# High halves of weight chunks 8 to 15 are brought in by casting DMAs on the GpSimd queue instead of a ScalarE copy

A Trainium2 kernel in raw Bass, reviewed for correctness before it was run.

## The reference

~~~python
import math
import jax, jax.numpy as jnp
from jax import lax
import numpy as np
D_MODEL = 1024
BATCH = 1
SEQ = 512
DEPTH = 1
EPS = 1e-6
CONV_CH = 512
CONV_K = 31
N_HEADS = 8
HEAD_DIM = 64
ATT_W = N_HEADS * HEAD_DIM
N_IDX_HEADS = 4
IDX_DIM = 64
TOPK_MAX = 256
Q_BLOCK = 128
NUM_BUCKETS = 32
MAX_DISTANCE = 128
SSM_HEADS = 8
SSM_HEAD_DIM = 64
SSM_INNER = SSM_HEADS * SSM_HEAD_DIM
SSM_GROUPS = 2
SSM_STATE = 128
SSM_CONV_K = 4
SSM_XBC = SSM_INNER + 2 * SSM_GROUPS * SSM_STATE
CHUNK = 128
D_MIX = CONV_CH + ATT_W + SSM_INNER
COL_SIZES = [CONV_CH, CONV_CH,
             ATT_W, ATT_W, ATT_W,
             N_IDX_HEADS * IDX_DIM, IDX_DIM, N_IDX_HEADS,
             SSM_INNER, SSM_XBC, SSM_HEADS]
SPLITS = [int(v) for v in np.cumsum(COL_SIZES)[:-1]]
D_IN = int(sum(COL_SIZES))
D_FF = 2816
FFN_CONV_K = 3
kernel_name = "hybrid_conv_dsa_ssd_block"
def rms_norm(x, g):
    xf = x.astype(jnp.float32)
    y = xf * lax.rsqrt(jnp.mean(xf * xf, axis=-1, keepdims=True) + EPS)
    return (y * g.astype(jnp.float32)).astype(x.dtype)
def layer_norm(x, g, b):
    xf = x.astype(jnp.float32)
    mu = jnp.mean(xf, axis=-1, keepdims=True)
    var = jnp.mean(jnp.square(xf - mu), axis=-1, keepdims=True)
    y = (xf - mu) * lax.rsqrt(var + EPS)
    return (y * g.astype(jnp.float32) + b.astype(jnp.float32)).astype(x.dtype)
def causal_dwconv(u, w, b):
    k_w, c = w.shape
    y = lax.conv_general_dilated(
        u, w[:, None, :].astype(u.dtype), window_strides=(1,), padding=[(k_w - 1, 0)],
        dimension_numbers=("NWC", "WIO", "NWC"), feature_group_count=c)
    return y + b.astype(u.dtype)
def t5_bucket(rel):
    n = jnp.maximum(rel, 0)
    max_exact = NUM_BUCKETS // 2
    nf = jnp.maximum(n, 1).astype(jnp.float32)
    large = max_exact + (jnp.log(nf / max_exact) / math.log(MAX_DISTANCE / max_exact)
                         * (NUM_BUCKETS - max_exact)).astype(jnp.int32)
    large = jnp.minimum(large, NUM_BUCKETS - 1)
    return jnp.where(n < max_exact, n, large)
def sparse_attention(q, k, v, iq, ik, iw, rel_bias):
    bsz, s_len = q.shape[0], q.shape[1]
    topk = min(TOPK_MAX, s_len // 4)
    n_blocks = s_len // Q_BLOCK
    s_pos = jnp.arange(s_len)
    def block(i):
        q0 = i * Q_BLOCK
        qb = lax.dynamic_slice_in_dim(q, q0, Q_BLOCK, 1)
        iqb = lax.dynamic_slice_in_dim(iq, q0, Q_BLOCK, 1)
        iwb = lax.dynamic_slice_in_dim(iw, q0, Q_BLOCK, 1)
        t_pos = q0 + jnp.arange(Q_BLOCK)
        dots = jnp.einsum("bqhd,bsd->bqsh", iqb, ik) * (IDX_DIM ** -0.5)
        score = jnp.einsum("bqsh,bqh->bqs", jax.nn.relu(dots), iwb) * (N_IDX_HEADS ** -0.5)
        causal = s_pos[None, :] <= t_pos[:, None]
        score = jnp.where(causal[None], score.astype(jnp.float32), -jnp.inf)
        _, idx = lax.top_k(score, topk)
        kg = jax.vmap(lambda kk, ii: kk[ii])(k, idx)
        vg = jax.vmap(lambda vv, ii: vv[ii])(v, idx)
        logits = jnp.einsum("bqhd,bqkhd->bqhk", qb, kg).astype(jnp.float32) * (HEAD_DIM ** -0.5)
        rel = t_pos[None, :, None] - idx
        bias = rel_bias[t5_bucket(rel)].astype(jnp.float32)
        logits = logits + jnp.transpose(bias, (0, 1, 3, 2))
        logits = jnp.where((rel >= 0)[:, :, None, :], logits, -jnp.inf)
        p = jax.nn.softmax(logits, axis=-1).astype(v.dtype)
        return jnp.einsum("bqhk,bqkhd->bqhd", p, vg)
    out = lax.map(block, jnp.arange(n_blocks))
    return jnp.transpose(out, (1, 0, 2, 3, 4)).reshape(bsz, s_len, ATT_W)
def ssd_scan(xh, dt, a, bm, cm):
    bsz, s_len, n_h, p_dim = xh.shape
    n_c = s_len // CHUNK
    rep = n_h // SSM_GROUPS
    bh = jnp.repeat(bm, rep, axis=2).reshape(bsz, n_c, CHUNK, n_h, SSM_STATE)
    ch = jnp.repeat(cm, rep, axis=2).reshape(bsz, n_c, CHUNK, n_h, SSM_STATE)
    xd = (xh.astype(jnp.float32) * dt[..., None]).reshape(bsz, n_c, CHUNK, n_h, p_dim)
    cs = jnp.cumsum((dt * a).reshape(bsz, n_c, CHUNK, n_h), axis=2)
    seg = cs[:, :, :, None, :] - cs[:, :, None, :, :]
    tri = jnp.tril(jnp.ones((CHUNK, CHUNK), dtype=bool))
    decay_ls = jnp.exp(jnp.where(tri[None, None, :, :, None], seg, -jnp.inf))
    scores = jnp.einsum("bclhn,bcshn->bclsh", ch, bh).astype(jnp.float32) * decay_ls
    y_diag = jnp.einsum("bclsh,bcshp->bclhp", scores, xd)
    decay_end = jnp.exp(cs[:, :, -1:, :] - cs)
    states = jnp.einsum("bclhn,bclh,bclhp->bchpn", bh.astype(jnp.float32), decay_end, xd)
    chunk_decay = jnp.exp(cs[:, :, -1, :])
    def step(h, inp):
        st, dec = inp
        return h * dec[:, :, None, None] + st, h
    h0 = jnp.zeros((bsz, n_h, p_dim, SSM_STATE), jnp.float32)
    _, prev = lax.scan(step, h0, (jnp.moveaxis(states, 1, 0), jnp.moveaxis(chunk_decay, 1, 0)))
    prev = jnp.moveaxis(prev, 0, 1)
    y_off = jnp.einsum("bclhn,bchpn,bclh->bclhp", ch.astype(jnp.float32), prev, jnp.exp(cs))
    return (y_diag + y_off).reshape(bsz, s_len, n_h, p_dim)
def setup_inputs(seed: int = 0) -> dict:
    key = jax.random.key(seed)
    ks = jax.random.split(key, 24)
    f32 = jnp.float32
    nrm = lambda k, shape, scale: jax.random.normal(k, shape, f32) * scale
    gain = lambda k, shape: 1.0 + 0.05 * jax.random.normal(k, shape, f32)
    dt0 = jnp.exp(jax.random.uniform(ks[14], (DEPTH, SSM_HEADS), f32, math.log(1e-3), math.log(1e-1)))
    return {
        "x": jax.random.normal(ks[0], (BATCH, SEQ, D_MODEL), f32),
        "rel_bias": nrm(ks[1], (NUM_BUCKETS, N_HEADS), 0.1),
        "norm_mix_g": gain(ks[2], (DEPTH, D_MODEL)),
        "w_in": nrm(ks[3], (DEPTH, D_MODEL, D_IN), D_MODEL ** -0.5),
        "conv_dw_w": nrm(ks[4], (DEPTH, CONV_K, CONV_CH), CONV_K ** -0.5),
        "conv_dw_b": nrm(ks[5], (DEPTH, CONV_CH), 0.02),
        "conv_ln_g": gain(ks[6], (DEPTH, CONV_CH)),
        "conv_ln_b": nrm(ks[7], (DEPTH, CONV_CH), 0.02),
        "q_norm_g": gain(ks[8], (DEPTH, HEAD_DIM)),
        "k_norm_g": gain(ks[9], (DEPTH, HEAD_DIM)),
        "ssm_conv_w": nrm(ks[10], (DEPTH, SSM_CONV_K, SSM_XBC), SSM_CONV_K ** -0.5),
        "ssm_conv_b": nrm(ks[11], (DEPTH, SSM_XBC), 0.02),
        "dt_bias": dt0 + jnp.log(-jnp.expm1(-dt0)),
        "a_log": jnp.log(jax.random.uniform(ks[12], (DEPTH, SSM_HEADS), f32, 1.0, 16.0)),
        "d_skip": gain(ks[13], (DEPTH, SSM_HEADS)),
        "ssm_norm_g": gain(ks[15], (DEPTH, SSM_INNER)),
        "w_out": nrm(ks[16], (DEPTH, D_MIX, D_MODEL), D_MIX ** -0.5),
        "norm_ffn_g": gain(ks[17], (DEPTH, D_MODEL)),
        "w_up": nrm(ks[18], (DEPTH, D_MODEL, 2 * D_FF), D_MODEL ** -0.5),
        "ffn_conv_w": nrm(ks[19], (DEPTH, FFN_CONV_K, 2 * D_FF), FFN_CONV_K ** -0.5),
        "ffn_conv_b": nrm(ks[20], (DEPTH, 2 * D_FF), 0.02),
        "w_down": nrm(ks[21], (DEPTH, D_FF, D_MODEL), D_FF ** -0.5),
    }
def reference(x, rel_bias, norm_mix_g, w_in, conv_dw_w, conv_dw_b, conv_ln_g, conv_ln_b,
              q_norm_g, k_norm_g, ssm_conv_w, ssm_conv_b, dt_bias, a_log, d_skip, ssm_norm_g,
              w_out, norm_ffn_g, w_up, ffn_conv_w, ffn_conv_b, w_down):
    bsz, s_len, _ = x.shape
    for i in range(DEPTH):
        h = rms_norm(x, norm_mix_g[i])
        proj = h @ w_in[i]
        ca, cg, q, k, v, iq, ik, iw, z, xbc, dt = jnp.split(proj, SPLITS, axis=-1)
        u = ca * jax.nn.sigmoid(cg)
        u = causal_dwconv(u, conv_dw_w[i], conv_dw_b[i])
        u = jax.nn.silu(layer_norm(u, conv_ln_g[i], conv_ln_b[i]))
        qh = rms_norm(q.reshape(bsz, s_len, N_HEADS, HEAD_DIM), q_norm_g[i])
        kh = rms_norm(k.reshape(bsz, s_len, N_HEADS, HEAD_DIM), k_norm_g[i])
        vh = v.reshape(bsz, s_len, N_HEADS, HEAD_DIM)
        att = sparse_attention(qh, kh, vh,
                               iq.reshape(bsz, s_len, N_IDX_HEADS, IDX_DIM), ik, iw, rel_bias)
        xbc = jax.nn.silu(causal_dwconv(xbc, ssm_conv_w[i], ssm_conv_b[i]))
        xs, bm, cm = jnp.split(xbc, [SSM_INNER, SSM_INNER + SSM_GROUPS * SSM_STATE], axis=-1)
        xs_h = xs.reshape(bsz, s_len, SSM_HEADS, SSM_HEAD_DIM)
        dtf = jax.nn.softplus(dt.astype(jnp.float32) + dt_bias[i].astype(jnp.float32))
        a = -jnp.exp(a_log[i].astype(jnp.float32))
        y = ssd_scan(xs_h, dtf, a,
                     bm.reshape(bsz, s_len, SSM_GROUPS, SSM_STATE),
                     cm.reshape(bsz, s_len, SSM_GROUPS, SSM_STATE))
        y = (y + d_skip[i].astype(jnp.float32)[:, None] * xs_h.astype(jnp.float32)).astype(x.dtype)
        y = rms_norm(y.reshape(bsz, s_len, SSM_INNER) * jax.nn.silu(z), ssm_norm_g[i])
        x = x + jnp.concatenate([u, att, y], axis=-1) @ w_out[i]
        h = rms_norm(x, norm_ffn_g[i])
        f = causal_dwconv(h @ w_up[i], ffn_conv_w[i], ffn_conv_b[i])
        fa, fg = jnp.split(f, 2, axis=-1)
        x = x + (jax.nn.silu(fg) * fa) @ w_down[i]
    return x
_drawn_inputs = setup_inputs
def setup_inputs(seed=0):
    import zlib
    import numpy as np
    out = dict(_drawn_inputs(seed))
    spreads = {}
    factors = {'rel_bias': 7.377,
     'conv_dw_b': 4.379,
     'conv_ln_g': 2.891,
     'conv_ln_b': 8.0,
     'q_norm_g': 8.0,
     'k_norm_g': 8.0,
     'ssm_conv_b': 3.871,
     'd_skip': 4.747,
     'ffn_conv_b': 4.471}
    for name, (base, spread) in spreads.items():
        noise = np.random.default_rng([zlib.crc32(name.encode()), seed]).standard_normal(out[name].shape)
        drawn = base * np.exp(spread * noise) if base else spread * noise
        out[name] = __import__('jax').numpy.asarray(drawn.astype(out[name].dtype))
    for name, factor in factors.items():
        out[name] = (out[name] * factor).astype(out[name].dtype)
    return out
~~~

## The kernel before

This version passed the check below.

Parts that the change does not touch are left out, as marked.

~~~python
from contextlib import ExitStack
import numpy as np
import concourse.bass as bass
from concourse import mybir
ALU = mybir.AluOpType
ACT = mybir.ActivationFunctionType
AX_X = mybir.AxisListType.X
F32 = mybir.dt.float32
F32R = mybir.dt.float32r
BF16 = mybir.dt.bfloat16
P = 128
SEQ, DM = 512, 1024
NT = SEQ // P
KD = DM // P
EPS = 1e-6
CONV_CH, CONV_K = 512, 31
NH, HD = 8, 64
NPAIR = NH // 2
NIH, ID = 4, 64
TOPK = 128
NBUCKET, MAXDIST = 32, 128
SH, SP_, SG, SK = 8, 64, 2, 4
D_FF, FK = 2816, 3
NF = D_FF // P
COLS = np.cumsum([0, CONV_CH, CONV_CH, 512, 512, 512, NIH * ID, ID, NIH, 512, 1024, SH])
C_CA, C_CG, C_Q, C_K, C_V, C_IQ, C_IK, C_IW, C_Z, C_XBC, C_DT = [int(v) for v in COLS[:-1]]
MASKED = -3.0e38
TAKEN = -3.3e38
NG = 640
R_CB, R_LG, R_LB, R_SW, R_SB, R_FB = 0, 4, 8, 12, 44, 52
R_QG, R_KG = 96, 97
N_ROW0 = 98
R_CW = N_ROW0
R_FW = R_CW + CONV_K * 4
N_PRM = R_FW + FK * 2 * NF
MIX_TILE = {"att": 4, "conv": 0, "ssm": 8}
CHUNKS = [("conv", 0), ("iq", 0), ("conv", 1)]
for what in "qkv":
    CHUNKS += [(what, 0), (what, 1)]
CHUNKS += [("conv", 2), ("conv", 3)] + [("xbc", j) for j in range(4)] + [("z", 0), ("z", 1)]
CHUNKS += [("out", (g, half)) for g in MIX_TILE for half in range(2)]
UP0 = len(CHUNKS)
NP2 = NF // 2
CHUNKS += [("up", j // 2 + NP2 * (j % 2)) for j in range(NF)]
DN0 = len(CHUNKS)
ND = 2 * NP2
NRAW, NHI, NPART, AHEAD = 4, 3, 5, 4
NSLOT = 2
PE_MASK = LOGIT = SEGACT = True
UNIT_AT = [0, 1, 2, 3, 4, 6, 7, 9, 11, 13, 15, 17, 19, 21, 23, 25]
BF_CONSTS = 3
def bucket_onehot():
# ... lines 53 to 55 left out
    large = half + (np.log(nf / np.float32(half)) / np.float32(np.log(MAXDIST / half))
                    * np.float32(NBUCKET - half)).astype(np.int32)
    b = np.where(n < half, n, np.minimum(large, NBUCKET - 1))
    return (np.arange(NBUCKET)[:, None] == b[None, :]).astype(np.float32)
FILL = {6: "aa", 7: "aaa", 8: "aaa", 10: "1121", 11: "1212", 12: "31213", 14: "2131",
        15: "21321", 16: "23112", 18: "31", 19: "23", 20: "121", 22: "31213", 23: "21a3",
        24: "21123a1", 25: "2", 26: "3", 27: "12", 28: "13", 30: "a213", 31: "12a13",
        32: "21321a", 33: "123", 34: "123", 35: "a121", 36: "32a3", 38: "232a", 39: "3223a",
        40: "2323", 42: "a232", 43: "a33a3", 44: "3a3a", 46: "3d3", 47: "d", 48: "addd",
        50: "add", 51: "a", 52: "ddda", 54: "ddd", 55: "a", 56: "ddda", 58: "ddd", 59: "ad",
        60: "dadd", 62: "dadd", 63: "dddd", 64: "d"}
POOL_SLOTS = {1: {15: 1, 16: 2, 21: 2, 22: 1, 23: 2, 24: 2, 29: 2, 30: 2, 31: 1, 32: 2, 33: 2,
                  34: 1, 35: 2, 36: 1, 37: 2, 38: 2, 39: 1, 40: 2, 41: 1},
              2: {43: 1, 44: 2, 45: 1, 46: 2, 47: 2, 48: 1, 49: 2, 50: 1, 51: 2, 52: 2, 53: 1,
                  54: 2, 55: 1, 56: 2, 57: 2, 58: 1, 59: 2, 60: 2, 61: 1, 62: 1}}
LN_SLOTS = (67, 67, 68, 68)
LNT_SLOTS = (70, 70, 71, 71)
CLO_SLOTS = (71, 71, 72, 72)
LATE_LO = CHUNKS.index(("out", ("att", 1)))
SSD_SLOTS = (68, 72, 76, 80)
DW_POOL = (1, 2)
POOL_COLS = 640
POOL_LO = []
def turn_banks(b):
    return 1 if 2 * P * (b + 1) <= 512 else 2
def make_plan():
    slots = [[("mg", n // 4, n % 4)] for n in range(4 * UP0)]
    front = [[] for _ in slots]
    def put(n, *steps):
        slots[n] += steps
    fill = [[] for _ in slots]
    for c in range(1, UP0 + 1):
        fill[4 * c - 4].append(("hi", c))
        fill[4 * c - (2 if c == LATE_LO else 3 if c < UP0 else 4)].append(("lo", c))
    streams = {str(b): iter([(k, b, r) for r in range(TOPK // 8) for k in ("topmax", "topmark")]
                            + [("sel", b)]) for b in (1, 2, 3)}
    for j in range(4):
        streams["abcd"[j]] = iter([("dw", j, i) for i in range(CONV_K)])
    def spread(steps, a, b):
        for i, st_ in enumerate(steps):
            fill[a + i * (b - a + 1) // len(steps)].append(st_)
    at = {c: 4 * n for n, c in enumerate(CHUNKS[:UP0])}
    put(2, ("prm",))
    put(3, ("ev", "cg", 0), ("ev", "ca", 0), ("small",), ("ev", "ik", 0))
    put(4, ("iwT",), ("dt", 0))
    put(5, ("dt", 1))
    put(6, ("ev", "iq", 0), ("dt", 2))
    put(8, ("ev", "iq", 1))
    for n, b, hs in ((8, 1, (0, 1, 2, 3)), (9, 2, (0, 1, 2, 3)), (10, 3, (0, 1)), (11, 3, (2, 3))):
        put(n, *[("idx", b, h) for h in hs])
    put(1, ("gtab",))
    for w, what in enumerate("qk"):
        n = at[(what, 1)]
        for t in range(NT):
# ... lines 110 to 130 left out
    for j in range(4):
        n = at[("conv", j)]
        if j:
            put(n + 2, ("ev", "cg", j))
            put(n + 4, ("ev", "ca", j))
        fill[n + 5].append(("glu", j))
    for j, counts in POOL_SLOTS.items():
        at_ = [n for n, k in counts.items() for _ in range(k)]
        for i, n in enumerate(at_):
            fill[n].append(("dw", j, i))
            if i:
# ... lines 142 to 150 left out
    for m in range(8):
        n = at[("xbc", 0)] + 2 * m + 2
        put(n, ("xbase", m))
        put(n + 1, *[("xtap", m, i) for i in range(1, SK)])
# ... lines 155 to 160 left out
    put(at[("z", 1)] + 6, ("siluz",))
    for t, n in enumerate(SSD_SLOTS):
        put(n, ("csr", t))
        front[n + 1].append(("seg", t))
# ... lines 165 to 175 left out
    for c in range(at[("out", ("att", 0))], 4 * UP0 - 1):
        (g, half), t = CHUNKS[c // 4][1], c % 4
        put(c + 1, ("wo", g, half, t))
    last = 4 * UP0 - 1
    put(last - 2, ("sq2", 0, 1))
    put(last - 1, ("norm2", 0), ("sq2", 1, 1), ("h2", 0), ("h2", 1))
    put(last, ("norm2", 1), ("sq2", 2, 1), ("h2ev", 0))
    return [step for parts in zip(front, slots, fill) for part in parts for step in part] + [
        ("norm2", 2), ("h2", 2), ("h2ev", 1), ("wo", "ssm", 1, NT - 1), ("up0", 0, 0),
        ("sq2", NT - 1, 1), ("norm2", 3), ("h2", 3), ("h2ev", 2), ("up0", 0, 1), ("h2ev", 3),
        ("up0", 1, 0), ("up0", 1, 1)]
PLAN = [("sqx", 0), ("norm", 0), ("sqx", 1), ("sqx", 2), ("norm", 1), ("sqx", 3), ("norm", 2),
        ("norm", 3), ("hTev", 0), ("hTev", 1), ("hi", 0), ("hTev", 2), ("hTev", 3), ("hTlo", 0),
        ("hTlo", 1), ("hTlo", 2), ("hTlo", 3), ("lo", 0), ("wsplit",)] + make_plan()
HT_LAST = ("hT", NT - 1, 1)
# ... lines 191 to 270 left out
HIGH = []
# ... lines 272 to 279 left out
FFN_BANK = [(len(ACC) + i) % 4 for i in range(4)]
ROUND0 = [(len(ACC) + i) // 4 for i in range(4)]
RING = {}
# ... lines 283 to 285 left out
PAIR_BANK = [(7, 4), (5, 6), tuple(FFN_BANK[0:2]), tuple(FFN_BANK[2:4])]
FIRST = (("m6", 1, 0), ("m2", 0, 2), ("m4", 2, 3), ("m1", 3, 1))
SECOND = (("m5", 2, 0), ("m3", 0, 2), ("m7", 1, 1))
DRAINS = [(len(ACC) + 3 - b) // 4 for b in range(4)]
DRAINS += [sum(RING[g][2] == b for g in AUX) for b in (4, 5, 6)] + [len(OUT)]
def build(nc, x, rel_bias, norm_mix_g, w_in, conv_dw_w, conv_dw_b, conv_ln_g, conv_ln_b, q_norm_g,
# ... lines 292 to 295 left out
    gdram = nc.dram_tensor("distance_table", (NH, NG), F32, kind="Internal").ap()
    wsums = nc.dram_tensor("weight_sums", (NP2 * P, 2560), F32, kind="Internal").ap()
    with ExitStack() as ctx:
# ... lines 299 to 310 left out
        K = 1024
# ... lines 312 to 334 left out
        gm_row = at("gm_row", [P, DM], F32, r3)
        ws_raw = at("small_raw", [P, KD, ID + 12], F32, r4)
        ws_hi = at("small_hi", [P, KD, ID + 12], F32R, r4 + 4608)
        ws_lo = at("small_lo", [P, KD, ID + 12], F32R, r4 + 9216)
        oneh = at("onehot_sb", [NBUCKET, NG], F32, r5)
        relb = at("relb", [NBUCKET, NH], F32, r5 + 2560)
# ... lines 341 to 395 left out
        draw = [wraw[:, DN0 % 2, :], at("down_raw1", [P, 2048], F32, mix0 + 76 * K)[:, :],
                wraw[:, 1 - DN0 % 2, :], at("down_raw3", [P, 2048], F32, h0)[:, :]]
        dhi = [whi[:, DN0 % 2, :], whi[:, 1 - DN0 % 2, :],
               at("down_hi2", [P, 2048], F32R, h0 + 8 * K)[:, :]]
        dlo = [wlo[:, DN0 % 2, :], wlo[:, 1 - DN0 % 2, :],
               at("down_lo2", [P, 2048], F32R, h0 + 16 * K)[:, :]]
        assert max(top[0], ffn + 16 * K) <= nc.sbuf_usable_end
        MIX = {"att": (att_hi, att_lo), "conv": (conv_hi, conv_lo), "ssm": (ssm_hi, ssm_lo)}
        free = [0]
        def col(n):
            free[0] += n
            return st[:, free[0] - n:free[0]]
        ssq, rstd = col(NT), col(NT)
        half_neg = col(32)
# ... lines 410 to 417 left out
        ncs = col(32)
        yss, yrs = col(NT), col(NT)
        bn6 = col(6)
        mv = col(2 * NT).rearrange("p (t c) -> p t c", c=2)
        lnr = col(NT)
        ssq2, rstd2 = col(2 * NT).rearrange("p (t h) -> p t h", h=2), col(NT)
        warm = col(2)
        assert free[0] <= 832
        bank = [ctx.enter_context(nc.psum_tensor(f"bank{b}", [P, 512], F32)) for b in range(8)]
        def sem(name):
            return ctx.enter_context(nc.semaphore(name))
        s_x = [sem(f"x_landed{t}") for t in range(NT)]
        s_const, s_rows, s_small, s_hbc, s_oneh = (
            sem(n) for n in ("consts_made", "rows_landed", "small_landed",
                             "head_params_landed", "onehot_landed"))
        s_gout, s_trev, s_x2, s_yout, s_gm, s_gf = (
            sem(n) for n in ("gtable_stored", "trev_landed", "x2_landed", "y_stored",
                             "gm_row_landed", "gf_row_landed"))
        w_landed = [sem(f"w_landed{n}") for n in range(NSLOT)]
        w_hi_ready, w_lo_ready = sem("w_hi_ready"), sem("w_lo_ready")
        pool_lo_ready = sem("pool_lo_ready")
        ws_hi_ready, ws_lo_ready = sem("ws_hi_ready"), sem("ws_lo_ready")
        acc_step, aux_done, out_done = sem("acc_step"), sem("aux_done"), sem("out_done")
        drained = [sem(f"drained{b}") for b in range(8)]
        dve_step, act_step, pool_step = sem("dve_step"), sem("act_step"), sem("pool_step")
        hi_evac = sem("hi_evac")
        ssq_ready, ms_ready, rstd_ready = sem("ssq_ready"), sem("ms_ready"), sem("rstd_ready")
        xn_ready = sem("xn_ready")
        sig_ready, glu_ready = sem("sig_ready"), sem("glu_ready")
        top_step = {b: sem(f"top_step{b}") for b in (1, 2, 3)}
        dw_taps = [sem(f"dw_taps{j}") for j in range(4)]
        dwp_ready = sem("dw_product_ready")
        relu_ready, relu_used, sel_ready = sem("relu_ready"), sem("relu_used"), sem("sel_ready")
        sq_used, qkms_ready, rqk_ready, qkn_ready = (
            sem(n) for n in ("sq_used", "qkms_ready", "rqk_ready", "qkn_ready"))
        exp_ready, rp_ready, prob_ready, bf_ready = (
            sem(n) for n in ("exp_ready", "rp_ready", "prob_ready", "bf_consts_ready"))
        ncs_ready = sem("ncs_ready")
        rows_ready = sem("cs_rows_ready")
        nx_ready, dte_ready, dtu_ready, dtl_ready, dta_ready = (
            sem(n) for n in ("nx_ready", "dte_ready", "dtu_ready", "dtl_ready", "dta_ready"))
        xbase_ready, xtap_ready, xbc_ready = sem("xbase_ready"), sem("xtap_ready"), sem("xbc_ready")
        z_ready = sem("z_ready")
# ... lines 461 to 480 left out
        def ps(*key):
            return bank[RING[key][2]]
        def finished(eng, *key):
            ring, n = RING[key][:2]
            if ring in ("acc", "out"):
                eng.wait_ge(acc_step if ring == "acc" else out_done, STEP[key])
            else:
                eng.wait_ge(aux_done, n + 1)
# ... lines 489 to 499 left out
                eng.wait_ge(glu_ready, j + 1)
                eng.tensor_scalar(u_acc[:, j, :], u_in[:, j, :], w,
                                  prm[:, R_CB + j:R_CB + j + 1], ALU.mult, ALU.add)\
                    .then_inc(dw_taps[j], 1)
            else:
                eng.wait_ge(dw_taps[j], i)
                eng.scalar_tensor_tensor(
                    out=u_acc[:, j, i:], in0=u_in[:, j, 0:SEQ - i], scalar=w,
                    in1=u_acc[:, j, i:], op0=ALU.mult, op1=ALU.add).then_inc(dw_taps[j], 1)
        def parts_of(p):
            a = part4[:, :, :] if p % NPART == NPART - 1 else part[:, p % NPART, :, :]
            return a[:, 0, :], a[:, 1, :]
        def width(p):
            return 2048 if p < NP2 else 1536
        def part_lo(eng, c, ready):
            cols = slice(0, POOL_COLS) if ready is pool_lo_ready else \
                slice(POOL_COLS if c in POOL_LO else 0, 2048)
            eng.wait_ge(w_hi_ready, c + 1)
            slot = c % NSLOT
            eng.tensor_tensor(wlo[:, slot, cols], wraw[:, slot, cols],
                              whi[:, slot, cols].bitcast(F32), ALU.subtract).then_inc(ready, 1)
        @block.sync
        def _(sp):
            def load(c):
                what, i = CHUNKS[c]
                if c >= NSLOT:
                    sp.wait_ge(w_lo_ready, c - NSLOT + 1)
                    if c - NSLOT in POOL_LO:
                        sp.wait_ge(pool_lo_ready, POOL_LO.index(c - NSLOT) + 1)
                slot = wraw[:, c % NSLOT, :]
                done = w_landed[c % NSLOT]
                if what in ("iq", "xbc"):
                    c0 = C_IQ if what == "iq" else C_XBC + 256 * i
                    src = w_in[:, c0:c0 + 256].rearrange("(k p) n -> p k n", p=P)
                    dst = slot.rearrange("p (k n) -> p k n", k=KD)
                    for a in (0, 4):
                        sp.dma_start(dst[:, a:a + 4], src[:, a:a + 4]).then_inc(done, 16)
                elif what in ("conv", "up"):
                    w, ca, cg = (w_in, C_CA, C_CG) if what == "conv" else (w_up, 0, D_FF)
                    dst = slot.rearrange("p (k s n) -> p k s n", k=KD, s=2)
                    for s, c0 in enumerate((cg, ca)):
                        src = w[:, c0 + P * i:c0 + P * i + P].rearrange("(k p) n -> p k n", p=P)
                        sp.dma_start(dst[:, :, s], src).then_inc(done, 16)
                else:
                    if what == "out":
                        src = w_out[P * MIX_TILE[i[0]]:P * (MIX_TILE[i[0]] + 4),
                                    512 * i[1]:512 * i[1] + 512]
                    else:
                        c0 = {"q": C_Q, "k": C_K, "v": C_V, "z": C_Z}[what]
                        src = w_in[512 * i:512 * i + 512, c0:c0 + 512]
                    src = src.rearrange("(k p) n -> p k n", p=P)
                    dst = slot.rearrange("p (k n) -> p k n", k=4)
                    for a in (0, 2):
                        sp.dma_start(dst[:, a:a + 2], src[:, a:a + 2]).then_inc(done, 16)
            def put_rows(r, v):
                sp.dma_start(rows[r % P:r % P + v.shape[0], r // P, :], v).then_inc(s_rows, 16)
            def vec(v):
                return v.rearrange("o (r c) -> (o r) c", c=P)
            for t in range(NT):
                sp.dma_start(x_sb[:, t, :], x[P * t:P * t + P, :]).then_inc(s_x[t], 16)
            load(0)
            wsrc = w_in.rearrange("(k p) n -> p k n", p=P)
            for c0, n, at_ in ((C_IK, ID, 0), (C_IW, NIH, ID), (C_DT, SH, ID + NIH)):
                sp.dma_start(ws_raw[:, :, at_:at_ + n], wsrc[:, :, c0:c0 + n]).then_inc(s_small, 16)
            sp.dma_start(oneh[:, :], onehot).then_inc(s_oneh, 16)
            sp.dma_start(relb[:, :], rel_bias).then_inc(s_oneh, 16)
            load(1)
            for w, v in enumerate((dt_bias, a_log, d_skip)):
                sp.dma_start(hbc[:, w, :], v.to_broadcast([P, SH])).then_inc(s_hbc, 16)
            sp.dma_start(gssm[:, :], ssm_norm_g.to_broadcast([P, 512])).then_inc(s_hbc, 16)
            put_rows(R_CB, vec(conv_dw_b))
            put_rows(R_LG, vec(conv_ln_g))
            put_rows(R_LB, vec(conv_ln_b))
            put_rows(R_SW, ssm_conv_w[0].rearrange("k (r c) -> (k r) c", c=P))
            put_rows(R_SB, vec(ssm_conv_b))
# ... lines 575 to 583 left out
            for s in PLAN:
                if s[0] == "lo" and s[1] + NSLOT < UP0 + 2:
                    load(s[1] + NSLOT)
                elif s[0] == "gtab":
                    evacuated(sp, "gt", 0)
# ... lines 589 to 591 left out
                    finished(sp, "hT", NT - 1, 1)
                    src = bass.AP(gdram.tensor, 0, [[1, P], [NG, NH], [1, 512]])
                    sp.wait_ge(xn_ready, NT)
                    sp.dma_start(tbias[:, :, :], src).then_inc(s_trev, 16)
                elif s == ("xt", 0):
                    for e in range(2):
# ... lines 598 to 613 left out
            def load_up(n, s):
                c = UP0 + 2 + s
                sp.wait_ge(w_lo_ready, n * 2 + (c - NSLOT + 1))
                dst = wraw[:, c % NSLOT, :].rearrange("p (k s n) -> p k s n", k=KD, s=2)
                for v, c0 in enumerate((D_FF, 0)):
                    src = w_up[:, bass.ds(n * P + (c0 + P * (1 + NP2 * s)), P)]
                    sp.dma_start(dst[:, :, v], src.rearrange("(k p) n -> p k n", p=P))\
                        .then_inc(w_landed[c % NSLOT], 16)
            load_up(0, 0)
            sp.wait_ge(acc_step, STEP[("wo", "conv", 1, NT - 1)])
            load_blocks(0)
            load_up(0, 1)
# ... lines 626 to 633 left out
            def load_down(p):
# ... lines 635 to 638 left out
                elif p == 3:
                    sp.wait_ge(acc_step, STEP0 + 2 * NF)
                elif p >= NRAW:
                    sp.wait_ge(w_lo_ready, DN0 + p - NRAW + 1)
                j = p % NP2
                r0, r1_ = P * j, P * (j + NP2)
                dst, done = draw[p % NRAW], d_landed[p % NRAW]
                if p < NP2:
                    sp.dma_start(dst[:, 0:512], w_down[r0:r0 + P, 0:512]).then_inc(done, 16)
                    sp.dma_start(dst[:, 512:2048], wsums[r0:r0 + P, 0:1536]).then_inc(done, 16)
                else:
                    sp.dma_start(dst[:, 0:1024], wsums[r0:r0 + P, 1536:2560]).then_inc(done, 16)
                    sp.dma_start(dst[:, 1024:1536], w_down[r1_:r1_ + P, 512:1024]).then_inc(done, 16)
            def store(t, half):
                f = slice(512 * half, 512 * half + 512)
# ... lines 654 to 664 left out
            load_down(ND - 1)
            for n, (t, half) in enumerate(((0, 1), (1, 1), (2, 1), (3, 1), (0, 0), (1, 0))):
                sp.wait_ge(x_added, 14 + 4 + n + 1)
                store(t, half)
            sp.wait_ge(s_yout, 16 * 2 * NT)
        @block.gpsimd
        def _(pool):
# ... lines 672 to 681 left out
            link(pool.affine_select(out=tri[:, :], in_=ones[:, :], compare_op=ALU.is_ge, fill=0.0,
                                    base=0, pattern=[[1, P]], channel_multiplier=-1))
            link(pool.memset(neg_l[:, :], 0.0))
            link(pool.affine_select(out=neg_q[:, :], in_=neg_l[:, :], compare_op=ALU.is_ge,
                                    fill=MASKED, base=0, pattern=[[-1, P]], channel_multiplier=1))
            link(pool.affine_select(out=neg_l[:, :], in_=neg_l[:, :], compare_op=ALU.is_ge,
                                    fill=MASKED, base=0, pattern=[[1, P]], channel_multiplier=-1))
            pool.sem_inc(s_const, 1)
            def inverse_root(out_, in_, ready):
                n = out_.free_size()
                pool.tensor_tensor(out_, in_, half_neg[:, 0:n], ALU.pow).then_inc(ready, 1)
            for s in PLAN:
                k = s[0]
                if k == "sqx":
                    t = s[1]
                    pool.wait_ge(ms_ready, t + 1)
                    inverse_root(rstd[:, t:t + 1], ssq[:, t:t + 1], rstd_ready)
                elif k == "qkms":
                    i = NT * "qk".index(s[1]) + s[2]
                    pool.wait_ge(qkms_ready, i + 1)
                    inverse_root(rqk[:, NH * i:NH * i + NH], ssqk[:, NH * i:NH * i + NH], rqk_ready)
                elif k == "dw" and s[1] in DW_POOL:
                    _, j, i = s
                    if i == 0:
                        tap(pool, j, i)
                    else:
                        pool.wait_ge(dw_taps[j], i)
                        pool.wait_ge(dwp_ready, DW_POOL.index(j) * (CONV_K - 1) + i)
                        pool.tensor_tensor(u_acc[:, j, i:], tapped[j][:, i % 4, 0:SEQ - i],
                                           u_acc[:, j, i:], ALU.add).then_inc(dw_taps[j], 1)
                elif k == "lo" and s[1] in POOL_LO:
                    part_lo(pool, s[1], pool_lo_ready)
                elif k == "seg":
                    t = s[1]
                    if t == 0:
                        finished(pool, "pv", NT - 1)
                        pool.wait_ge(dta_ready, 1)
                        pool.wait_ge(s_hbc, 64)
                        for tt in range(NT):
                            evacuated(pool, "xs", tt)
                        pool.wait_ge(ecs_ready, 1)
                    else:
                        finished(pool, "yd", t - 1)
# ... lines 725 to 729 left out
                    def per_head(ap):
                        return ap.unsqueeze(2).to_broadcast([P, SH, SP_])
                    pool.tensor_tensor(x3, v3, per_head(dtv[:, SH * t:SH * t + SH]), ALU.mult)\
                        .then_inc(xd_ready, 1)
# ... lines 734 to 738 left out
                elif k == "yms":
                    pool.wait_ge(yms_ready, s[1] + 1)
                    inverse_root(yrs[:, s[1]:s[1] + 1], yss[:, s[1]:s[1] + 1], yrs_ready)
                elif s[0] == "sq2" and s[2] == 1:
                    t = s[1]
                    pool.wait_ge(ms2_ready, t + 1)
                    inverse_root(rstd2[:, t:t + 1], ssq2[:, t, 0:1], rstd2_ready)
                elif k == "x2g":
                    t = s[1]
                    pool.wait_ge(s_gf, 16)
                    evacuated(pool, "wo", "ssm", 0, t)
                    pool.tensor_tensor(x2n[:, t, 0:512], x2[:, t, 0:512], gf_row[:, 0:512],
                                       ALU.mult).then_inc(x2g_ready, 1)
                elif k == "lnn":
                    pool.wait_ge(lnv_ready, s[1] + 1)
                    inverse_root(lnr[:, s[1]:s[1] + 1], mv[:, s[1], 1:2], lnr_ready)
        @block.scalar
        def _(act):
            n_link = [0]
            def link(ins):
                n_link[0] += 1
                ins.then_inc(act_step, 1)
                act.wait_ge(act_step, n_link[0])
            def high(out_, in_):
                act.activation(out_, in_, ACT.Copy).then_inc(hi_evac, 1)
            def take(dst, *key):
                finished(act, *key)
                drain(act.activation(dst, ps(*key)[:, :], ACT.Copy), *key)
            def split_hi(c):
                act.wait_ge(w_landed[c % NSLOT], 32 * (c // NSLOT + 1))
                if c >= NSLOT:
                    act.wait_ge(acc_step, STEP[("chunk", c - NSLOT)])
                act.activation(whi[:, c % NSLOT, :], wraw[:, c % NSLOT, :], ACT.Copy)\
                    .then_inc(w_hi_ready, 1)
            act.dma_start(gm_row[:, :], norm_mix_g.to_broadcast([P, DM])).then_inc(s_gm, 16)
            act.wait_ge(s_const, 1)
            act.activation(warm[:, 0:1], half_neg[:, 0:1], ACT.Square)
            def norm_hi(dst, key, t):
                for g in range(2):
                    finished(act, key, t, g)
                    high(dst[:, 4 * g:4 * g + 4, P * t:P * t + P],
                         ps(key, t, g)[:, :].rearrange("p (k q) -> p k q", k=4))
            for s in PLAN:
                k = s[0]
                if k == "prm":
                    finished(act, "prm")
                    drain(act.activation(prm[:, :], ps("prm")[:, 0:N_PRM], ACT.Copy), "prm")
                elif k == "gtab":
                    for i in range(2):
                        finished(act, "gt", i)
                        n = 512 if i == 0 else NG - 512
# ... lines 790 to 801 left out
                elif k == "ev":
# ... lines 803 to 811 left out
                    if s == ("ev", "z", 0):
                        act.wait_ge(dw_taps[DW_POOL[1]], CONV_K)
                    dst = {"iq": iqT, "v": v_tok, "z": z_tok, "cg": u_acc, "ca": u_in}.get(what)
                    take(dst[:, i, :], what, i)
                elif k == "glu":
                    j = s[1]
                    evacuated(act, "cg", j)
                    act.activation(u_acc[:, j, :], u_acc[:, j, :], ACT.Sigmoid).then_inc(sig_ready, 1)
                elif s == ("dt", 0):
# ... lines 821 to 824 left out
                elif s == ("dt", 1):
                    act.wait_ge(dtu_ready, 1)
                    act.activation(dtl, dtu, ACT.Ln).then_inc(dtl_ready, 1)
                elif k == "hi":
                    split_hi(s[1])
                elif k == "idx":
                    _, b, h = s
                    i = (b - 1) * NIH + h
                    W = P * (b + 1)
# ... lines 834 to 849 left out
                elif k == "qkT":
                    dst, g = (qT, R_QG) if s[1] == "q" else (kT, R_KG)
                    finished(act, *s)
                    evacuated(act, "prm")
                    drain(act.activation(dst[:, s[2], :], ps(*s)[:, :], ACT.Copy,
                                         scale=prm[:, g:g + 1]), *s)
                elif k == "xbase":
                    m = s[1]
                    finished(act, "xbc", m)
                    act.activation(xbcT[:, m, :], ps("xbc", m)[:, :], ACT.Identity,
                                   bias=prm[:, R_SB + m:R_SB + m + 1],
                                   scale=prm[:, R_SW + 24 + m:R_SW + 25 + m])\
                        .then_inc(xbase_ready, 1)
                elif k == "silux":
                    for m in range(8):
                        evacuated(act, "xbc", m)
                        act.activation(xbcT[:, m, :], xbcT[:, m, :], ACT.Silu).then_inc(xbc_ready, 1)
                elif k == "siluz":
# ... lines 868 to 878 left out
                elif k == "share":
                    u = s[1]
                    W = P * (u // NPAIR + 1)
# ... lines 882 to 886 left out
                elif k == "evT":
                    _, u, b, e = s
                    W = P * (b + 1)
# ... lines 890 to 976 left out
            def up_two(n, pair=False, last=False):
                for s in range(2):
# ... lines 979 to 981 left out
                    else:
                        act.wait_ge(w_landed[c % NSLOT], n * 32 + 32 * (c // NSLOT + 1))
                    act.wait_ge(acc_step, n * 4 + (STEP0 + 2 * s))
                    act.activation(whi[:, c % NSLOT, :], wraw[:, c % NSLOT, :], ACT.Copy)\
                        .then_inc(w_hi_ready, 1)
                    act.wait_ge(gg_ready, n * 2 + (s + 1))
                    for v in range(2):
                        act.wait_ge(acc_step, n * 4 + STEP0 + 2 * s + v + 1)
                        if last and (s, v) == (1, 1):
                            act.wait_ge(d_landed[1], 32)
# ... lines 992 to 1011 left out
            def down_hi(p):
                act.wait_ge(d_landed[p % NRAW], 32 * (p // NRAW + 1))
                if p == 2:
                    act.wait_ge(acc_step, STEP0 + 2 * NF)
                else:
                    act.wait_ge(pair_done, p - NHI + 1)
                act.activation(dhi[p % NHI][:, 0:width(p)], draw[p % NRAW][:, 0:width(p)], ACT.Copy)\
                    .then_inc(w_hi_ready, 1)
            def parts_hi(p):
                act.wait_ge(g_sum_ready, 2 * p + 2)
                if p == AHEAD:
                    act.wait_ge(acc_step, STEP0 + 2 * NF)
                else:
                    act.wait_ge(pair_done, p - NPART + 1)
                hi, sums = parts_of(p)[0], gsum[p % 2]
                n = 768 if p < NP2 else 512
                act.activation(hi[:, 0:n], sums[:, 0:n], ACT.Copy).then_inc(ghi_ready, 1)
                plain = g_raw[:, p + NP2, 256:512] if p < NP2 else g_raw[:, p - NP2, 0:256]
                act.activation(hi[:, n:n + 256], plain, ACT.Copy).then_inc(ghi_ready, 1)
            up_two(0)
            with act.Fori(1, AHEAD + 1) as n:
# ... lines 1033 to 1036 left out
            act.activation(dhi[1][:, 1024:2048], draw[1][:, 1024:2048], ACT.Copy)\
                .then_inc(w_hi_ready, 1)
            for p in range(2, ND):
                down_hi(p)
# ... lines 1041 to 1047 left out
        def _(dve):
# ... lines 1049 to 1062 left out
            for s in PLAN:
# ... lines 1064 to 1132 left out
                elif k == "idx":
                    _, b, h = s
                    i = (b - 1) * NIH + h
                    W = P * (b + 1)
# ... lines 1137 to 1159 left out
                elif k == "sel":
                    b = s[1]
                    W = P * (b + 1)
# ... lines 1163 to 1187 left out
                elif k == "logit":
                    _, u, b, hp = s
                    W = P * (b + 1)
# ... lines 1191 to 1375 left out
            def up_two(n, pair=False, last=False):
                for s in range(2):
                    c = UP0 + s + 1
                    dve.wait_ge(w_hi_ready, n * 2 + (c + 1))
                    dve.tensor_tensor(wlo[:, c % NSLOT, :], wraw[:, c % NSLOT, :],
                                      whi[:, c % NSLOT, :].bitcast(F32), ALU.subtract)\
# ... lines 1382 to 1413 left out
                    if last and s == 1:
                        dve.wait_ge(w1_hi_ready, 1)
                        dve.tensor_tensor(dlo[1][:, 0:1024], draw[1][:, 0:1024],
                                          dhi[1][:, 0:1024].bitcast(F32), ALU.subtract)\
                            .then_inc(w1_lo_ready, 1)
                        dve.wait_ge(w_hi_ready, DN0 + 2)
                        dve.tensor_tensor(dlo[1][:, 1024:2048], draw[1][:, 1024:2048],
                                          dhi[1][:, 1024:2048].bitcast(F32), ALU.subtract)\
# ... lines 1422 to 1437 left out
            def down_lo(p):
                dve.wait_ge(w_hi_ready, DN0 + p + 1)
                f = slice(0, width(p))
                dve.tensor_tensor(dlo[p % NHI][:, f], draw[p % NRAW][:, f],
# ... lines 1442 to 1531 left out
        def _(pe):
# ... lines 1533 to 1547 left out
            def first_pass(w, h, first, last, f=slice(0, SEQ)):
                w = w[:, 0, :].rearrange("p (k s n) -> p k s n", k=KD, s=2)
                for v in range(2):
# ... lines 1551 to 1553 left out
                    if last:
                        ins.then_inc(acc_step, 1)
            def turn_norm(src, key, t):
                for g in range(2):
                    if key == "h2T":
# ... lines 1559 to 1563 left out
                    ring = RING[(key, t, g)][0]
                    ins.then_inc({"acc": acc_step, "aux": aux_done, "out": out_done}[ring], 1)
            for s in PLAN:
                k = s[0]
# ... lines 1568 to 1574 left out
                elif k == "up0":
# ... lines 1576 to 1584 left out
                    if part:
                        ins.then_inc(acc_step, 1)
                elif k == "prm":
                    pe.wait_ge(s_const, 1)
# ... lines 1589 to 1595 left out
                elif k == "small":
                    pe.wait_ge(ws_lo_ready, 1)
                    claim(pe, "ik", 0)
                    product(ps("ik", 0)[0:ID + 12, :],
                            [(ws_hi[:, kk, :], ws_lo[:, kk, :], hhi[:, kk, :], hlo[:, kk, :])
                             for kk in range(KD)]).then_inc(aux_done, 1)
                elif k == "iwT":
                    evacuated(pe, "ik", 0)
# ... lines 1604 to 1616 left out
                elif k == "mg":
                    _, c, q = s
                    what, i = CHUNKS[c]
                    if c == 0:
                        if q == 0:
                            pe.wait_ge(w_hi_ready, 1)
                            claim(pe, "cg", 0)
                            claim(pe, "ca", 0)
# ... lines 1625 to 1643 left out
                    if what in ("iq", "xbc", "conv"):
# ... lines 1645 to 1650 left out
                        if q % 2:
                            ins.then_inc(acc_step, 1)
                        continue
                    w_h, w_l = (w[:, c % NSLOT, :].rearrange("p (k n) -> p k n", k=4)
# ... lines 1655 to 1676 left out
                    if whole or i == 1 or q == 3:
                        ins.then_inc(acc_step, 1)
                elif k == "idx":
                    _, b, h = s
# ... lines 1681 to 1693 left out
                elif k == "score":
# ... lines 1695 to 1697 left out
                    W = P * (b + 1)
# ... lines 1699 to 1711 left out
                elif k == "turn":
                    _, u, b, hp, bank_ = s
                    W = P * (b + 1)
# ... lines 1715 to 1829 left out
            for v in range(2):
                pe.wait_ge(drained[FFN_BANK[2 + v]], ROUND0[2 + v])
                channels(UP0 + 1, v, bank[FFN_BANK[2 + v]][:, :], range(KD)).then_inc(acc_step, 1)
            with pe.Fori(0, NF // 2 - 1) as n:
                for s in range(2):
                    c = UP0 + s
                    pe.wait_ge(w_lo_ready, n * 2 + (c + 3))
                    for v in range(2):
                        i = 2 * s + v
                        pe.wait_ge(drained[FFN_BANK[i]], n + (ROUND0[i] + 1))
                        channels(c, v, bank[FFN_BANK[i]][:, :], range(KD)).then_inc(acc_step, 1)
            def part_product(p, m, w_col, g_col, t, first, last):
                g_hi, g_lo = parts_of(p)
# ... lines 1843 to 1888 left out
_INS = ["x", "rel_bias", "norm_mix_g", "w_in", "conv_dw_w", "conv_dw_b", "conv_ln_g", "conv_ln_b",
        "q_norm_g", "k_norm_g", "ssm_conv_w", "ssm_conv_b", "dt_bias", "a_log", "d_skip",
        "ssm_norm_g", "w_out", "norm_ffn_g", "w_up", "ffn_conv_w", "ffn_conv_b", "w_down"]
def kernel(**inputs):
# ... lines 1893 to 1897 left out
    args = [nc.dram_tensor(n, a.shape, mybir.dt.from_np(a.dtype), kind="ExternalInput").ap()
            for n, a in arrays.items()]
    out = nc.dram_tensor("out_x", (1, SEQ, DM), F32, kind="ExternalOutput").ap()
# ... lines 1901 to 1904 left out
~~~

## The change

Eight of the streamed weight chunks, 8 to 15, need, like the others, a float32r high half next to the raw float32 copy. The change takes the rounding copy off ScalarE for these chunks and lets a GpSimd DMA load the same DRAM columns straight into `whi`, casting on the way. The address arithmetic moves into `parts_of_chunk`, so that the raw load and the casting load share it. ScalarE only waits for the cast to land and then raises `w_hi_ready`, so that the consumers stay as they were.

~~~diff
--- before.py
+++ after.py
@@ -73,8 +73,9 @@
 CLO_SLOTS = (71, 71, 72, 72)
 LATE_LO = CHUNKS.index(("out", ("att", 1)))
 SSD_SLOTS = (68, 72, 76, 80)
 DW_POOL = (1, 2)
+CAST = range(8, 16)
 POOL_COLS = 640
 POOL_LO = []
 def turn_banks(b):
     return 1 if 2 * P * (b + 1) <= 512 else 2
@@ -435,8 +436,9 @@
                              "gm_row_landed", "gf_row_landed"))
         w_landed = [sem(f"w_landed{n}") for n in range(NSLOT)]
         w_hi_ready, w_lo_ready = sem("w_hi_ready"), sem("w_lo_ready")
         pool_lo_ready = sem("pool_lo_ready")
+        cast_landed = [sem(f"cast_landed{i}") for i in range(NSLOT)]
         ws_hi_ready, ws_lo_ready = sem("ws_hi_ready"), sem("ws_lo_ready")
         acc_step, aux_done, out_done = sem("acc_step"), sem("aux_done"), sem("out_done")
         drained = [sem(f"drained{b}") for b in range(8)]
         dve_step, act_step, pool_step = sem("dve_step"), sem("act_step"), sem("pool_step")
@@ -517,41 +519,40 @@
             eng.wait_ge(w_hi_ready, c + 1)
             slot = c % NSLOT
             eng.tensor_tensor(wlo[:, slot, cols], wraw[:, slot, cols],
                               whi[:, slot, cols].bitcast(F32), ALU.subtract).then_inc(ready, 1)
+        def parts_of_chunk(c, slot):
+            what, i = CHUNKS[c]
+            if what in ("iq", "xbc"):
+                c0 = C_IQ if what == "iq" else C_XBC + 256 * i
+                src = w_in[:, c0:c0 + 256].rearrange("(k p) n -> p k n", p=P)
+                dst = slot.rearrange("p (k n) -> p k n", k=KD)
+                return [(dst[:, a:a + 4], src[:, a:a + 4]) for a in (0, 4)]
+            if what in ("conv", "up"):
+                w, ca, cg = (w_in, C_CA, C_CG) if what == "conv" else (w_up, 0, D_FF)
+                dst = slot.rearrange("p (k s n) -> p k s n", k=KD, s=2)
+                return [(dst[:, :, s], w[:, c0 + P * i:c0 + P * i + P]
+                         .rearrange("(k p) n -> p k n", p=P)) for s, c0 in enumerate((cg, ca))]
+            if what == "out":
+                src = w_out[P * MIX_TILE[i[0]]:P * (MIX_TILE[i[0]] + 4),
+                            512 * i[1]:512 * i[1] + 512]
+            else:
+                c0 = {"q": C_Q, "k": C_K, "v": C_V, "z": C_Z}[what]
+                src = w_in[512 * i:512 * i + 512, c0:c0 + 512]
+            src = src.rearrange("(k p) n -> p k n", p=P)
+            dst = slot.rearrange("p (k n) -> p k n", k=4)
+            return [(dst[:, a:a + 2], src[:, a:a + 2]) for a in (0, 2)]
         @block.sync
         def _(sp):
             def load(c):
-                what, i = CHUNKS[c]
                 if c >= NSLOT:
                     sp.wait_ge(w_lo_ready, c - NSLOT + 1)
                     if c - NSLOT in POOL_LO:
                         sp.wait_ge(pool_lo_ready, POOL_LO.index(c - NSLOT) + 1)
                 slot = wraw[:, c % NSLOT, :]
                 done = w_landed[c % NSLOT]
-                if what in ("iq", "xbc"):
-                    c0 = C_IQ if what == "iq" else C_XBC + 256 * i
-                    src = w_in[:, c0:c0 + 256].rearrange("(k p) n -> p k n", p=P)
-                    dst = slot.rearrange("p (k n) -> p k n", k=KD)
-                    for a in (0, 4):
-                        sp.dma_start(dst[:, a:a + 4], src[:, a:a + 4]).then_inc(done, 16)
-                elif what in ("conv", "up"):
-                    w, ca, cg = (w_in, C_CA, C_CG) if what == "conv" else (w_up, 0, D_FF)
-                    dst = slot.rearrange("p (k s n) -> p k s n", k=KD, s=2)
-                    for s, c0 in enumerate((cg, ca)):
-                        src = w[:, c0 + P * i:c0 + P * i + P].rearrange("(k p) n -> p k n", p=P)
-                        sp.dma_start(dst[:, :, s], src).then_inc(done, 16)
-                else:
-                    if what == "out":
-                        src = w_out[P * MIX_TILE[i[0]]:P * (MIX_TILE[i[0]] + 4),
-                                    512 * i[1]:512 * i[1] + 512]
-                    else:
-                        c0 = {"q": C_Q, "k": C_K, "v": C_V, "z": C_Z}[what]
-                        src = w_in[512 * i:512 * i + 512, c0:c0 + 512]
-                    src = src.rearrange("(k p) n -> p k n", p=P)
-                    dst = slot.rearrange("p (k n) -> p k n", k=4)
-                    for a in (0, 2):
-                        sp.dma_start(dst[:, a:a + 2], src[:, a:a + 2]).then_inc(done, 16)
+                for dst, src in parts_of_chunk(c, slot):
+                    sp.dma_start(dst, src).then_inc(done, 16)
             def put_rows(r, v):
                 sp.dma_start(rows[r % P:r % P + v.shape[0], r // P, :], v).then_inc(s_rows, 16)
             def vec(v):
                 return v.rearrange("o (r c) -> (o r) c", c=P)
@@ -699,8 +700,13 @@
                 elif k == "qkms":
                     i = NT * "qk".index(s[1]) + s[2]
                     pool.wait_ge(qkms_ready, i + 1)
                     inverse_root(rqk[:, NH * i:NH * i + NH], ssqk[:, NH * i:NH * i + NH], rqk_ready)
+                elif k == "hi" and s[1] in CAST:
+                    c = s[1]
+                    pool.wait_ge(acc_step, STEP[("chunk", c - NSLOT)])
+                    for dst, src in parts_of_chunk(c, whi[:, c % NSLOT, :]):
+                        pool.dma_start(dst, src).then_inc(cast_landed[c % NSLOT], 16)
                 elif k == "dw" and s[1] in DW_POOL:
                     _, j, i = s
                     if i == 0:
                         tap(pool, j, i)
@@ -764,8 +770,12 @@
             def take(dst, *key):
                 finished(act, *key)
                 drain(act.activation(dst, ps(*key)[:, :], ACT.Copy), *key)
             def split_hi(c):
+                if c in CAST:
+                    act.wait_ge(cast_landed[c % NSLOT], 32 * ((c - CAST[0]) // NSLOT + 1))
+                    act.sem_inc(w_hi_ready, 1)
+                    return
                 act.wait_ge(w_landed[c % NSLOT], 32 * (c // NSLOT + 1))
                 if c >= NSLOT:
                     act.wait_ge(acc_step, STEP[("chunk", c - NSLOT)])
                 act.activation(whi[:, c % NSLOT, :], wraw[:, c % NSLOT, :], ACT.Copy)\
~~~

## The check

The check is the build for the chip, then a run in the instruction-level simulator with its race detector on. The run must end, and the outputs must be finite and agree with the reference within bounds. The ways it can end:

A. it passes
B. a data race: two accesses to the same memory (SBUF, PSUM or DRAM) that nothing orders, a PSUM bank conflict among them
C. a semaphore race: a wait that different increments can meet, or an increment or clear that is not ordered with a wait and can change what the wait sees
D. deadlock or hang: instructions wait on each other for ever, whether the build finds the cycle, the simulator stops, or the run times out
E. NaN or inf turns up in an output or on the way
F. wrong values: finite, but they differ from the reference by more than the check allows
G. a read of memory that was never written or still holds another tile's data, or an access out of bounds
H. the build refuses the kernel: no space, an operand or instruction that the hardware rules do not allow, or a check of the builder such as low-precision accumulation
I. the chip stops the program with an error

## The review, before the run

**Which chunks.** `CHUNKS` gives 8 = v1, 9 and 10 = conv 2 and 3, 11 to 14 = xbc 0 to 3, 15 = z0. `NSLOT` is 2, so the slots alternate.

**`wraw`, raw half (highest risk).** SP writes it in `load(c)` and increments `w_landed[c % NSLOT]` by 32 per chunk. VectorE reads it in `part_lo`, whose only wait is `eng.wait_ge(w_hi_ready, c + 1)`.

In the old code that wait was enough. ScalarE first executed `act.wait_ge(w_landed[c % NSLOT], 32 * (c // NSLOT + 1))`, so `w_hi_ready` also meant that the raw chunk had landed.

The new branch of `split_hi` waits only on `cast_landed`, increments `w_hi_ready` and returns before the `w_landed` wait. Take c = 8:
- SP starts the raw load after `w_lo_ready >= 7`.
- Pool starts the cast after `acc_step` reaches `STEP[("chunk", 6)]`.
- ScalarE sees `cast_landed[0] >= 32` and raises `w_hi_ready` to 9.
- VectorE then reads `wraw[:, 0, :]`.

No edge leads from the completion of SP's two DMAs to that read. The casting DMAs are separate transfers on another queue, and the Trainium skill's page "DMA: Bandwidth & Descriptors" says that only the completion semaphore orders a transfer with what follows.

The next visible wait on `w_landed[0]` is at chunk 16, for 288. That is too late for chunks 8, 10, 12 and 14; slot 1 has the same gap until chunk 17.

SP's `load(10)` waits only for `w_lo_ready >= 9`. It therefore also overwrites slot 0 without proof that load 8 has landed.

In time the raw load is probably early: it is issued around plan slot 21, while the subtraction stands at slot 29. Values may well come out right, but a happens-before check still sees an unordered write and read. A `w_landed` wait in the elided VectorE "lo" handler would save it, but the old code had no need of one.

**`whi`.** Pool's DMA overwrites the slot after chunk c − 2 is finished on the PE. That product needed `w_lo_ready` for c − 2, so VectorE's read and ScalarE's earlier write are behind it too. New readers go through `cast_landed`, then ScalarE, then `w_hi_ready`. Chunk 16's ScalarE write follows ScalarE's own wait for cast 14. Safe.

**`cast_landed` counts.** Two DMAs of 16 per chunk. The waits are 32, 64, 96, 128 for chunks 8, 10, 12, 14, and the same for 9, 11, 13, 15. They match. A later cast in a slot is issued only after the earlier chunk was consumed.

**`w_hi_ready`.** There is still one increment per chunk, so later absolute counts hold. `act.sem_inc` is not attached to an engine instruction. At the change from chunk 7 (activation increment) to chunk 8 (sequencer increment), it could in principle overtake the activation of chunk 7. The steps in between probably drain it. This is a smaller suspicion.

**Deadlock.** Pool waits at the same plan step, and on the same `acc_step` value, as ScalarE did before. At `fill[4c-4]`, chunk c − 2 is already earlier in the plan. ScalarE waits on Pool's DMA of the same step. No cycle found.

**Build rules.** The same skill page allows a casting DMA only from GpSimd and counts a float32r destination as a cast, so the queue is right. A conv chunk has about 1024 runs of 512 bytes, which is modest. Two more semaphores are unlikely to be too many.

**Shapes.** `parts_of_chunk` repeats the old slices for every kind of chunk, and the `whi` slot has the same 2048 columns.

**Numerics.** The low half is raw minus the high half actually stored, so a slightly different rounding in the DMA is compensated.

**Least trusted place:** the early return in `split_hi`, together with `part_lo` reading `wraw`.

A 9%, B 79%, C 5%, D 1%, E 1%, F 1%, G 1%, H 2%, I 1%

Forecast: B

## The result

The version failed with a data race.

~~~text
RaceCondition: Single-core race (core 0)
READ(w_raw_59) without proper synchronization with prior op WRITE(w_raw_59) that updates w_landed0 to 144, but this READ only waited on w_landed0 >= 128. The prior op is SDMA packets on HWDGE queue of SP (qSPDynamicHW) engines 0,1,2,3,4,5,6,7,8,9,10,11,12,13,14,15 (#44 on engine 0).
Prior Instruction I-190 :  SP DMACopy wait:S[w_lo_ready]>=7 out=[dt.float32@w_raw_59_set:[[4096, 128], [512, 2], [1, 512]]] in=[dt.float32@in_w_in_set+2269184:[[4428, 128], [566784, 2], [1, 512]]] queue=qSPDynamicHW mode=Copy oob_is_err=True cce_op=AluOpType.bypass single_packet=False ant_dge_precooked=True  update:S[w_landed0]+=16
Current Instruction I-2196 : DVE TensorTensor wait:S[w_hi_ready]>=9 out=[dt.float32r@w_lo_61_set:[[4096, 128], [1, 2048]]] in=[dt.float32@w_raw_59_set:[[4096, 128], [1, 2048]], dt.float32@w_hi_60_set:[[4096, 128], [1, 2048]]] op=AluOpType.subtract  update:S[w_lo_ready]++1
~~~

## The repair

A later version passed the same check. Against the failing version:

~~~diff
--- before.py
+++ after.py
@@ -511,18 +511,20 @@
         def parts_of(p):
             a = part4[:, :, :] if p % NPART == NPART - 1 else part[:, p % NPART, :, :]
             return a[:, 0, :], a[:, 1, :]
         def width(p):
             return 2048 if p < NP2 else 1536
         def part_lo(eng, c, ready):
             cols = slice(0, POOL_COLS) if ready is pool_lo_ready else \
                 slice(POOL_COLS if c in POOL_LO else 0, 2048)
             eng.wait_ge(w_hi_ready, c + 1)
+            if c in CAST:
+                eng.wait_ge(w_landed[c % NSLOT], 32 * (c // NSLOT + 1))
             slot = c % NSLOT
             eng.tensor_tensor(wlo[:, slot, cols], wraw[:, slot, cols],
                               whi[:, slot, cols].bitcast(F32), ALU.subtract).then_inc(ready, 1)
         def parts_of_chunk(c, slot):
             what, i = CHUNKS[c]
             if what in ("iq", "xbc"):
                 c0 = C_IQ if what == "iq" else C_XBC + 256 * i
                 src = w_in[:, c0:c0 + 256].rearrange("(k p) n -> p k n", p=P)
                 dst = slot.rearrange("p (k n) -> p k n", k=KD)
~~~

## Why

**The fault.** `part_lo` reads two buffers, `wraw` and `whi`, but its only wait is `eng.wait_ge(w_hi_ready, c + 1)`. Before the change that wait covered both. ScalarE raised `w_hi_ready` with an activation that read `wraw`, and that activation came after `act.wait_ge(w_landed[c % NSLOT], 32 * (c // NSLOT + 1))`. So `w_hi_ready` also meant that the raw chunk had landed.

The new branch of `split_hi` waits on `cast_landed`, executes `act.sem_inc(w_hi_ready, 1)` and returns. For chunks 8 to 15 the `w_landed` wait is never reached, so `w_hi_ready` now vouches for `whi` only.

**The numbers in the message.** They fit chunk 8, the first in `CAST`.
- Slot 0 held chunks 0, 2, 4 and 6 before it. Each added 32, so `w_landed0` stands at 128. VectorE knows that value through ScalarE's wait for chunk 6, 32 * (6 // 2 + 1) = 128.
- `load(8)` waits for `w_lo_ready >= 7`, as the prior instruction shows. Its two DMAs raise `w_landed0` to 144 and then 160. The one named is the first. Its source offset, 2269184 = 512 * 4428 + 2048, is row 512 and column `C_V`, which is the first part of ("v", 1).
- The subtraction is the VectorE instruction with `S[w_hi_ready]>=9`, so c = 8. It reads all 2048 columns of the slot, knowing only 128.

The cast's issue proves nothing about the raw load. Pool waits for chunk 6's product, while the raw load runs on SP's queue with its own semaphore.

**The repair.** Two added lines do the work: `if c in CAST:` and `eng.wait_ge(w_landed[c % NSLOT], 32 * (c // NSLOT + 1))`. For c = 8 the wait is 160, which needs the full count of both DMAs. No later load can supply part of that count, because `load(10)` waits for `w_lo_ready >= 9`, which this subtraction raises. For chunks 14 and 15 the value is 256, the eighth load of each slot.

This is a cure and not a silencing. The read now follows the landing itself. The write over the slot by `load(c + 2)` follows too, since it waits for `w_lo_ready` from that read. Chunks outside `CAST` still get the order through ScalarE, so they need no new wait. Every changed line in the repair serves this fault.

**Not settled.** The message names one unordered read, that of chunk 8. That chunks 9 to 15 had the same gap follows from the code and was not reported. Whether the failing version would have computed wrong values was not run. The later version passes with the bare `act.sem_inc` still in place, so the check did not object to that.

## On a chip

It could do harm on a chip: if SP's load of a `CAST` chunk is still in flight, VectorE can subtract from words of the previous chunk that are still in that slot, and the low half is then wrong, with no error. This rests on the code and on the Trainium skill's page "DMA: Bandwidth & Descriptors", by which only the full completion count shows that the data has landed. In the plan the load stands well ahead of the read, so a bad value may be rare; no chip run is shown.

## The review in hindsight

The forecast was right. The deciding step was to ask what `w_hi_ready` had implied before the change: "so `w_hi_ready` also meant that the raw chunk had landed". From there the early return in `split_hi` was seen to drop the `w_landed` wait, and the review traced c = 8, the chunk and slot that the tool names. It also kept apart probable timing from proven order, and named the write by `load(10)` as open for the same reason.

One side count is off: "A conv chunk has about 1024 runs of 512 bytes" holds for each of the chunk's two DMAs (128 partitions times 8), so the chunk has 2048. The conclusion that the load is modest does not change.

## What to carry to other kernels

When a producer step is replaced, list everything its completion semaphore used to imply, including waits that the old instruction made before it started. A consumer that reads two buffers behind one semaphore can lose the order on one of them if the new producer touches only the other. A DMA that was issued early has not thereby landed: find the wait for its full semaphore count on the path to each reader, and work out its value for the first chunk that the change affects.
